# A change to a kernel

A Trainium2 kernel in raw Bass. Each change is traced through the code before it is run; then its result is given, and at the end why.

## The inputs

From the reference program:

~~~python
D_MODEL = 1024
BATCH = 1
SEQ = 256
DEPTH = 1
D_MIX = D_MODEL
D_CONV = D_MIX // 2
D_RET = D_MIX - D_CONV
N_RET_HEADS = 4
RET_HEAD_DIM = D_RET // N_RET_HEADS
CONV_WIDTH = 31
CHUNK = 128
D_FF = ((8 * D_MODEL // 3 + 255) // 256) * 256
D_PLE = 256
ROPE_BASE = 10000.0
EPS = 1e-6
D_IN = 2 * D_CONV + 4 * D_RET
DEPTH_2 = 2
GRID_W = 64
CTX_LEN = 256
N_MIXERS = 2
HEAD_DIM = 64
DA_HEADS = D_MODEL // (2 * HEAD_DIM)
NA_HEADS = D_MODEL // HEAD_DIM
NA_WIN_ROWS = 8
NA_WIN_COLS = 16
D_FF_2 = ((8 * D_MODEL + 3 * 256 - 1) // (3 * 256)) * 256
ROPE_THETA = 10000.0
Q_BLOCK = 128
_drawn_inputs = setup_inputs
def setup_inputs(seed=0):
    out = dict(first_inputs(seed))
    for name, value in second_inputs(seed + 1).items():
        if name != "x":
            out[name + "_2"] = value
    return out
def setup_inputs(seed=0):
    import zlib
    import numpy as np
    out = dict(_drawn_inputs(seed))
    spreads = {}
    factors = {'mix_pre_norm': 4.377,
     'conv_dw_b': 4.599,
     'conv_ln_w': 8.0,
     'conv_ln_b': 8.0,
     'mix_post_norm': 7.416,
     'ffn_pre_norm': 7.502,
     'ffn_post_norm': 8.0,
     'ple_post_norm': 8.0,
     'ada_b_2': 4.408,
     'norm_mix_2': 8.0,
     'norm_ffn_2': 5.067,
     'da_lambda_q1_2': 7.526,
     'da_lambda_k1_2': 8.0,
     'da_subln_2': 8.0,
     'na_rpb_2': 200.0,
     'norm_final_2': 23.274}
    for name, (base, spread) in spreads.items():
        noise = np.random.default_rng([zlib.crc32(name.encode()), seed]).standard_normal(out[name].shape)
        drawn = base * np.exp(spread * noise) if base else spread * noise
        out[name] = __import__('jax').numpy.asarray(drawn.astype(out[name].dtype))
    for name, factor in factors.items():
        out[name] = (out[name] * factor).astype(out[name].dtype)
    return out
~~~

## The kernel

This version passes the check below. Parts that the changes do not touch are left out, as marked.

~~~python
from contextlib import ExitStack
import numpy as np
import concourse.bass as bass
# ... lines 4 to 9 stand in the diff
P = 128
D = 1024
KT = D // P
SEQ = 256
NT = 2 * SEQ
# ... lines 15 to 17 left out
HALF = 4
UNIT = HALF * 256
SLOTS = 4
CONV_W = 31
CONV_T = 4
RET_H = 4
# ... lines 24 to 32 left out
        self.name, self.step0, self.steps, self.pair0 = name, step0, steps, pair0
        self.per_pair = 3 if name.startswith("dn") else 1
        self.body = 1 if name == "pp" else 2 * self.per_pair
        self.iters = steps // self.body
        self.pairs = 4 if name == "pp" else steps // self.per_pair
def plan():
    out, step, pair = {}, 0, 0
    for name, steps in PHASES:
# ... lines 41 to 44 left out
PH, STEPS = plan()
UNITS = 2 * STEPS
XL_COUNT = {"m0": 6 * KT, "f0": 8 * KT, "m1": 10 * KT, "f1": 11 * KT}
# ... lines 48 to 54 stand in the diff
    PAT[_n] = (_at, _w)
# ... lines 56 to 64 stand in the diff
            if name not in sems:
                sems[name] = ctx.enter_context(nc.semaphore(name))
            return sems[name]
# ... lines 68 to 73 left out
        def at(name, shape, offset, dt=F32):
            size = 4 * int(np.prod(shape[1:]))
            assert offset + size <= base + arena_bytes, (name, offset + size - base - arena_bytes)
            return nc.alloc_sbuf_tensor_at(name, shape, dt, offset=offset)
        def sb(name, shape, dt=F32):
            o = cursor[0]
            cursor[0] = (o + 4 * int(np.prod(shape[1:])) + 31) // 32 * 32
            return at(name, shape, o, dt)
# ... lines 82 to 84 left out
            def take(self, name, shape, dt=F32):
                o = self.o
                self.o = (o + 4 * int(np.prod(shape[1:])) + 31) // 32 * 32
                assert self.o <= self.end, (name, self.o - self.end)
                return at(name, shape, o, dt)
        h = sb("h", [P, KT, NT])
        xs_at = cursor[0]
        xh = sb("xh", [P, KT, NT], F32R)
        xl = sb("xl", [P, KT, NT], F32R)
        y = sb("y", [P, KT, NT])
        y_at = cursor[0] - 4 * KT * NT
# ... lines 96 to 99 left out
        prm = sb("prm", [P, NPAR])
        ones = sb("ones", [P, P])
        ident = sb("ident", [P, P])
        mod = sb("mod", [P, 2, 48, 2])
# ... lines 104 to 110 stand in the diff
        sq = at("sq", [P, KT, NT], xs_at)
        fh = {SEQ: at("fh1", [P, FT, SEQ], big_at, F32R), NT: at("fh2", [P, FT, NT], big_at, F32R)}
        fl = {SEQ: at("fl1", [P, FT, SEQ], big_at + 4 * FT * SEQ, F32R),
              NT: at("fl2", [P, FT, NT], big_at + 4 * FT * NT, F32R)}
# ... lines 115 to 120 left out
        cy = r.take("cy", [P, CONV_T, SEQ])
        sw = r.take("sw", [P, 8, SEQ])
        st = r.take("st", [P, RET_H, 384])
        on = r.take("on", [P, 2, RET_H, P])
# ... lines 125 to 132 stand in the diff
        pth = r.take("pth", [P, 2, SEQ], F32R)
        ptl = r.take("ptl", [P, 2, SEQ], F32R)
        ppo = r.take("ppo", [P, KT, SEQ])
# ... lines 136 to 148 stand in the diff
        q1 = r.take("q1", [P, KT, SEQ])
        k1 = r.take("k1", [P, KT, NT])
        v1 = r.take("v1", [P, 4, D])
# ... lines 152 to 159 left out
        ps = ctx.enter_context(nc.psum_tensor("ps", [P, 8, 512], F32))
        def par_ap(name, a=0, n=None):
            o, w = PAT[name]
            n = w - a if n is None else n
            return prm[:, o + a:o + a + n]
# ... lines 165 to 171 stand in the diff
            o, w = PAT[name]
            n = w - a if n is None else n
            return prm[:, o + a:o + a + n]
        def run(eng, ph, body, peel=0):
# ... lines 176 to 182 left out
        def pair_done(eng, ph, i, pair):
            eng.wait_ge(units_done, i * (2 * ph.body) + (2 * ph.step0 + 2 * ph.per_pair * (pair + 1) + SLOTS))
        def settled(eng):
            eng.wait_ge(S("x_in"), 16)
        class Link:
            def __init__(self, eng, name):
                self.eng, self.sem, self.n, self.off = eng, S(name), 0, 0
            def __call__(self, ins):
                self.n += 1
                ins.then_inc(self.sem, 1)
# ... lines 193 to 195 left out
            def end(self, iters):
                assert self.n - self.n0 == self.per, (self.n - self.n0, self.per)
                self.n, self.off = self.n0 + self.per * iters, 0
        block = ctx.enter_context(nc.Block())
        @block.sync
        def _(sp):
# ... lines 202 to 240 stand in the diff
        @block.gpsimd
        def _(pool):
            def low(u_, slot):
                pool.wait_ge(hi_ready, u_ + 1)
                nc.gpsimd.tensor_tensor(wl[:, slot, :, :], raw[:, slot, :, :], wh[:, slot, :, :].bitcast(F32),
                                        ALU.subtract).then_inc(lo_ready, 1)
            pool.sem_inc(lo_ready, SLOTS)
            nc.gpsimd.memset(eps[:], EPS).then_inc(S("consts"), 1)
# ... lines 249 to 255 left out
        def _(act):
            def high(u_, n, slot):
                act.wait_ge(landed[slot], n * 16)
                act.wait_ge(units_done, u_ + 1)
                nc.scalar.activation(wh[:, slot, :, :], raw[:, slot, :, :], ACT.Copy).then_inc(hi_ready, 1)
            def high_step(ph, i, j):
                for half in range(2):
# ... lines 263 to 265 left out
                    high(i * (2 * ph.body) + c, i * (2 * ph.body // SLOTS) + (c // SLOTS + 1), c % SLOTS)
            def stream_only(ph, peel=0):
                def body(i):
# ... lines 269 to 278 stand in the diff
            def split(sem, count0, src, n, scale=None):
                for k in range(KT):
                    act.wait_ge(S(sem), count0 + k + 1)
                    nc.scalar.activation(xh[:, k, 0:n], src[:, k, 0:n], ACT.Copy,
                                         scale=1.0 if scale is None else scale[:, k:k + 1]).then_inc(S("xh_ready"), 1)
            def split_shifted(count0, l, shift, n):
                for k in range(KT):
                    act.wait_ge(S("xr_ready"), count0 + k + 1)
                    for c in range(n // SEQ):
                        t = slice(c * SEQ, c * SEQ + SEQ)
# ... lines 289 to 297 stand in the diff
            nc.scalar.activation(lam4[:, 2:4], lam4[:, 0:2], ACT.Exp).then_inc(S("lam_exp"), 1)
            act.wait_ge(S("x_in"), 16)
# ... lines 300 to 303 left out
            act.wait_ge(bank_free, PH["in_v"].pair0 + 2)
# ... lines 305 to 308 left out
            nc.scalar.activation(u[:, 4:8, :], u[:, 4:8, :], ACT.Sigmoid).then_inc(S("sig_ready"), 1)
            nc.scalar.activation(u[:, 16:20, :], u[:, 16:20, :], ACT.Silu).then_inc(S("gate_ready"), 1)
# ... lines 311 to 321 left out
            for c in range(CONV_T):
                nc.scalar.activation(mix[:, c, :], cy[:, c, :], ACT.Silu, scale=par_ap("ln_w", c, 1),
                                     bias=par_ap("ln_b", c, 1)).then_inc(S("mix_conv"), 1)
            act.wait_ge(S("mix_conv"), CONV_T)
            split("mix_ret", 0, mix, SEQ)
            stream_only(PH["out"])
            act.wait_ge(bank_free, PH["gu"].pair0 + 2)
# ... lines 329 to 332 left out
            def gate_up(ph, n, f0):
                def body(i):
                    for j in range(2):
                        high_step(ph, i, j)
                        pair_done(act, ph, i, j)
                        act.wait_ge(S("f_lo"), i * 2 + (f0 + j + 1))
                        nc.scalar.activation(sil[:, j, 0:n], ps[:, 2 * j, 0:n], ACT.Silu).then_inc(S("silu_ready"), 1)
# ... lines 340 to 345 stand in the diff
            act.wait_ge(bank_free, PH["pp"].pair0 + 2)
            act.dma_start(ptf[:], pin).then_inc(S("p_in"), 16)
# ... lines 348 to 352 left out
            def gate_e(i):
                ph = PH["pg"]
                for j in range(2):
                    high_step(ph, i, j)
                    pair_done(act, ph, i, j)
# ... lines 358 to 363 stand in the diff
            act.wait_ge(S("h_ready"), 3 * KT)
            act.dma_start(rope[:], tab_rope).then_inc(S("rope_in"), 16)
            for l in range(2):
                norm(f"m{l}", h, NT)
                split_shifted((2 + 2 * l) * KT, l, 0, NT)
                stream_only(PH[f"q{l}"])
                if l == 1:
                    act.wait_ge(S("xl_ready"), XL_COUNT["m1"])
                    act.dma_start(mask[:], tab_mask).then_inc(S("mask_in"), 16)
# ... lines 373 to 380 left out
                if l == 0:
                    act.wait_ge(bank_free, PH["v0"].pair0 + 2)
                    for b in range(4):
                        src, dst = slice(32 * b, 32 * b + 32), slice(32 * (b ^ 1), 32 * (b ^ 1) + 32)
# ... lines 385 to 390 stand in the diff
                        for m in range(2):
                            act.wait_ge(S("s_max"), v + 1)
                            for t in range(1 if k3 < 2 else 2):
                                c = slice(0, 512) if k3 < 2 else slice(t * 256, t * 256 + 256)
                                nc.scalar.activation(e2[:, q, m, c], ps[:, 2 * q + m, c], ACT.Exp, scale=0.125,
                                                     bias=sm[:, q, 2 * t + m:2 * t + m + 1],
                                                     accum_out=sm[:, q, 4 + 2 * t + m:5 + 2 * t + m])\
                                    .then_inc(S("e_ready"), 2 if k3 < 2 else 1)
                    def probs(v, q):
                        act.wait_ge(S("pt_psum"), v + 3)
# ... lines 401 to 406 stand in the diff
                                act.wait_ge(S("s_ready"), i * 6 + (w + 3))
                                settled(act)
                                nc.scalar.activation(qkr[:, w // 3, :, SEQ:NT], qk[:, :, i * 2 + w // 3, SEQ:NT], ACT.Copy)\
# ... lines 410 to 414 left out
                    act.wait_ge(S("o_taken"), 2 + 3 * DA_H)
# ... lines 416 to 419 left out
                    nc.scalar.activation(ort[:], ort[:], ACT.Sqrt, scale=1.0 / P, bias=eps[:, 0:1]).then_inc(S("da_root"), 1)
# ... lines 421 to 426 left out
                else:
# ... lines 428 to 433 left out
                    with act.Fori(0, KT // 2) as i:
                        for w in range(8):
# ... lines 436 to 443 left out
                            nc.scalar.activation(e1[:, q, :], s1[:, q, :], ACT.Exp, bias=sm1[:, w % 4, 1:2],
                                                 accum_out=sm1[:, w % 4, 2:3]).then_inc(S("ne_ready"), 1)
# ... lines 446 to 462 left out
                act.wait_ge(bank_free, PH[f"dn{l}"].pair0 + PH[f"dn{l}"].pairs + 2)
            norm("final", h, SEQ)
        @block.tensor
        def _(pe):
            def unit_ready(ph, i, j, half):
                c = 2 * (ph.step0 + j) + half
                pe.wait_ge(lo_ready, i * (2 * ph.body) + (c + 1 + SLOTS))
                return c % SLOTS
            def banks_ready(ph, i, pair):
                pe.wait_ge(bank_free, i * 2 + (ph.pair0 + pair + 1))
            def three(o, wa, wb, xa, xb, start, stop):
# ... lines 474 to 490 stand in the diff
                        if j % ph.per_pair == 0:
                            banks_ready(ph, i, pair)
                        for half in range(2):
                            slot = unit_ready(ph, i, j, half)
                            k0 = 2 * HALF * (j % ph.per_pair) + HALF * half
                            for o in range(2):
                                c = slice(o * P, o * P + P)
                                for kk in range(min(HALF, ktiles - k0)):
                                    k = k0 + kk
# ... lines 500 to 507 stand in the diff
                    for j in range(2):
                        banks_ready(ph, i, j)
                        for half in range(2):
                            slot = unit_ready(ph, i, j, half)
                            for t in range(tiles):
                                o = ps[:, 2 * j + t // 2, (t % 2) * 256:(t % 2) * 256 + 256]
                                for kk in range(HALF):
# ... lines 515 to 519 left out
                                    mm = nc.tensor.matmul(o, xa, wl[:, slot, kk, :], start=False, stop=s1_,
                                                          skip_group_check=True)
                            mm.then_inc(units_done, 1)
                run(pe, ph, body)
            def norm_sum(name, n):
# ... lines 525 to 527 left out
                for k in range(KT):
                    if k % 2 == 0:
                        pe.wait_ge(S("sq_ready"), 4 * m + k // 2 + 1)
# ... lines 531 to 537 stand in the diff
            pe.wait_ge(S("tab_in"), 16)
            norm_sum("pre1", SEQ)
            pe.wait_ge(S("xl_ready"), KT)
            features(PH["in_f"], SEQ)
            tokens(PH["in_v"], 2)
            pe.wait_ge(S("ret_roped"), 1)
            pe.wait_ge(bank_free, PH["out"].pair0 + 2)
# ... lines 545 to 552 left out
            for hd in range(RET_H):
# ... lines 554 to 557 left out
                mm = nc.tensor.matmul(ps[:, 3, c], st[:, hd, 256:384], vb[:, 1, c], start=False, stop=True)
            mm.then_inc(S("ret_o"), 1)
            pe.wait_ge(S("ret_on"), 1)
            for hd in range(RET_H):
                for t in range(2):
                    mm = nc.tensor.transpose(ps[:, hd // 2, (hd % 2) * 256 + t * P:(hd % 2) * 256 + t * P + P],
                                             on[:, t, hd, :], ident[:])
            mm.then_inc(S("ret_t"), 1)
            pe.wait_ge(S("conv_tap"), CONV_T * CONV_W)
            for c in range(CONV_T):
                mm = nc.tensor.matmul(ps[:, 4, 0:SEQ], ones[:], cy[:, c, :], start=c == 0, stop=c == CONV_T - 1)
            mm.then_inc(S("ln_sum"), 1)
            pe.wait_ge(S("dev_sq"), 1)
            for c in range(CONV_T):
                mm = nc.tensor.matmul(ps[:, 5, 0:SEQ], ones[:], sq[:, c, 0:SEQ], start=c == 0, stop=c == CONV_T - 1)
            mm.then_inc(S("ln_sum"), 1)
            pe.wait_ge(S("xl_ready"), 2 * KT)
            features(PH["out"], SEQ)
# ... lines 576 to 584 stand in the diff
            ph = PH["pp"]
            pe.wait_ge(S("p_lo"), 1)
            slots = [unit_ready(ph, 0, 0, half) for half in range(2)]
            flat = [(wh[:, s, :, :].rearrange("p a b -> p (a b)"), wl[:, s, :, :].rearrange("p a b -> p (a b)")) for s in slots]
            for pair in range(4):
                pe.wait_ge(bank_free, ph.pair0 + pair + 1)
                for o in range(2 * pair, 2 * pair + 2):
                    for k in range(2):
                        mm = three(ps[:, 2 * (pair % 2) + o % 2, 0:SEQ], flat[k][0][:, o * P:o * P + P],
                                   flat[k][1][:, o * P:o * P + P], pth[:, k, :], ptl[:, k, :], k == 0, k == 1)
                if pair < 3:
                    mm.then_inc(S("pp_ready"), 1)
            mm.then_inc(units_done, 2)
            pe.wait_ge(S("xl_ready"), 4 * KT)
            features(PH["pg"], SEQ)
            norm_sum("ple1", SEQ)
            for l in range(2):
# ... lines 602 to 608 left out
                if l == 0:
                    def scores(v, hh, k3, q):
                        pe.wait_ge(S("e_ready"), v * 4 + 4)
                        for m in range(2):
                            rows = slice(64 * m, 64 * m + 64)
                            if k3 < 2:
                                mm = nc.tensor.matmul(ps[:, 2 * q + m, :], qkr[rows, hh, 0, k3 * P:k3 * P + P],
                                                      qkr[rows, hh, 1, :], start=True, stop=True)
                            else:
                                for t in range(2):
                                    mm = nc.tensor.matmul(ps[:, 2 * q + m, t * 256:t * 256 + 256],
# ... lines 620 to 655 left out
                else:
                    def nvalues(v, tile, hh, q):
                        pe.wait_ge(S("ne_ready"), v + 3)
                        pe.wait_ge(S("npt_ready"), v + 1)
                        for c in range(4):
                            mm = nc.tensor.transpose(ps[:, 4 + q, c * P:c * P + P], e1[:, q, c * P:c * P + P], ident[:])
# ... lines 662 to 664 left out
                        for c in range(4):
                            mm = nc.tensor.matmul(ps[:, 6 + q, 0:64], pt1[:, q, c, :],
                                                  v1[:, c, bass.ds(tile * P + hh * 64, 64)], start=c == 0, stop=c == 3)
                        mm.then_inc(S("npv_done"), 1)
                    with pe.Fori(0, KT // 2) as i:
                        for w in range(8):
# ... lines 671 to 675 left out
                            nc.tensor.matmul(ps[:, q, :], qks[rows, b, t * P:t * P + P], qks[rows, b, SEQ:],
                                             start=True, stop=True).then_inc(S("ns_ready"), 1)
# ... lines 678 to 681 left out
                    for t in range(2):
                        for b in range(2):
                            for hd in range(4):
                                c = (4 * b + hd) * P
                                mm = nc.tensor.transpose(ps[:, b + 2 * t, hd * P:hd * P + P], o1[:, t, c:c + P], ident[:])
                            mm.then_inc(S("no_t"), 1)
                    pe.wait_ge(S("nol_ready"), 4)
# ... lines 689 to 697 stand in the diff
        @block.vector
# ... lines 699 to 705 stand in the diff
            dve.wait_ge(S("prm_in"), 16)
            for m in range(2):
                V.tensor_tensor(y[:, m, 0:64], par_ap("lam", 128 * m, 64), par_ap("lam", 128 * m + 64, 64), ALU.mult)\
# ... lines 709 to 718 left out
            def scale_in(src, n, gain):
# ... lines 720 to 722 left out
                for k in range(KT):
                    xh_count[0] += 1
                    dve.wait_ge(S("xh_ready"), xh_count[0])
                    V.scalar_tensor_tensor(xl[:, k, 0:n], y[:, k, 0:n], gain[:, k:k + 1], xh[:, k, 0:n].bitcast(F32),
                                           ALU.mult, ALU.subtract).then_inc(S("xl_ready"), 1)
            def modulate(l, w, n):
                parts = [slice(c * SEQ, c * SEQ + SEQ) for c in range(n // SEQ)]
                for k in range(KT):
                    for c, t in enumerate(parts):
                        ins = V.scalar_tensor_tensor(y[:, k, t], h[:, k, t], gsc[:, l, w, k, c:c + 1], rstd[:, t],
                                                     ALU.mult, ALU.mult)
                    ins.then_inc(S("xr_ready"), 1)
                for k in range(KT):
                    for c, t in enumerate(parts):
                        xh_count[0] += 1
# ... lines 738 to 747 stand in the diff
                                           par_ap(name, l * KT, KT).unsqueeze(2).to_broadcast([P, KT, 2]),
                                           ALU.add, ALU.mult).then_inc(S("gsc_ready"), 1)
                dve.wait_ge(S("gsc_ready"), 2 * (l + 1))
            def low_of(src, n):
                for k in range(KT):
                    xh_count[0] += 1
                    dve.wait_ge(S("xh_ready"), xh_count[0])
                    V.tensor_tensor(xl[:, k, 0:n], src[:, k, 0:n], xh[:, k, 0:n].bitcast(F32), ALU.subtract)\
                        .then_inc(S("xl_ready"), 1)
            def add_normed(src, gain):
                for k in range(KT):
                    V.scalar_tensor_tensor(src[:, k, 0:SEQ], src[:, k, 0:SEQ], gain[:, k:k + 1], rstd[:, 0:SEQ],
                                           ALU.mult, ALU.mult).then_inc(S("post_scaled"), 1)
# ... lines 761 to 763 left out
                    V.tensor_tensor(h[:, k, 0:SEQ], h[:, k, 0:SEQ], src[:, k, 0:SEQ], ALU.add).then_inc(S("h_ready"), 1)
            post = [0]
# ... lines 766 to 771 stand in the diff
                            src = src.rearrange("p a (r c) -> p a r c", c=64)[:, :, :, ::-1]
                            to = to.rearrange("p a (r c) -> p a r c", c=64)
                        V.tensor_scalar(to, src, 1.0, None, ALU.mult).then_inc(bank_free, 1)
                run(dve, ph, body)
# ... lines 776 to 781 stand in the diff
                                        1.0, None, ALU.mult).then_inc(bank_free, 1)
                run(dve, ph, body)
            def take_gated(ph, n, l, w):
                def body(i):
                    for j in range(2):
                        pair_done(dve, ph, i, j)
                        for o in range(2):
                            for c in range(n // SEQ):
# ... lines 790 to 792 left out
                                hk = h[:, bass.ds(k, 1), t].rearrange("p a b -> p (a b)")
                                ins = V.scalar_tensor_tensor(hk, ps[:, 2 * j + o, t], g, hk, ALU.mult, ALU.add)
                        ins.then_inc(bank_free, 1)
                run(dve, ph, body)
# ... lines 797 to 802 stand in the diff
                        dve.wait_ge(S("f_hi"), i * 2 + (f0 + j + 1))
                        f1 = bass.ds(i * 2 + j, 1)
                        V.tensor_tensor(fl[n][:, f1, :].rearrange("p a b -> p (a b)"), ft[:, j, 0:n],
# ... lines 806 to 811 stand in the diff
            take_tokens(PH["in_v"], 2, vb)
            dve.wait_ge(S("ret_swap"), 32)
            dve.wait_ge(S("ret_in"), 32)
            V.tensor_tensor(u[:, 8:16, :], u[:, 8:16, :], rcs[:, 0:1, :].to_broadcast([P, 8, SEQ]), ALU.mult)
            link(V.tensor_tensor(sw[:], sw[:], rcs[:, 1:2, :].to_broadcast([P, 8, SEQ]), ALU.mult))
            V.tensor_tensor(u[:, 8:16, :], u[:, 8:16, :], sw[:], ALU.add).then_inc(S("ret_roped"), 1)
            for hd in range(RET_H):
                dve.wait_ge(S("ret_sc"), hd + 1)
                V.tensor_tensor(st[:, hd, :], ps[:, hd % 2, 0:384], dt_[:, hd, :], ALU.mult).then_inc(S("ret_s"), 1)
# ... lines 821 to 844 left out
            for c in range(CONV_T):
                ins = V.scalar_tensor_tensor(cy[:, c, :], ps[:, 4, 0:SEQ], -1.0 / 512, cy[:, c, :], ALU.mult, ALU.add)
# ... lines 847 to 873 left out
            def gated_e(i):
                ph = PH["pg"]
                for j in range(2):
                    dve.wait_ge(S("sigm_ready"), i * 2 + (j + 1))
                    pp2 = ppo[:, bass.ds(i * 4 + 2 * j, 2), :]
                    V.tensor_tensor(pp2, pp2, sil[:, j, :].rearrange("p (a b) -> p a b", a=2), ALU.mult).then_inc(bank_free, 1)
# ... lines 880 to 882 left out
            for l in range(2):
# ... lines 884 to 886 left out
                modulate(l, 0, NT)
                if l == 0:
                    take(PH["q0"], NT, qk[:, 0, :, :])
                    take(PH["k0"], NT, qk[:, 1, :, :])
# ... lines 891 to 896 stand in the diff
                        V.tensor_tensor(qkr[:, hh, :, 0:SEQ], qk[:, :, hd, 0:SEQ].rearrange("p m a b -> p m (a b)"),
                                        rope[:, 0:1, :].to_broadcast([P, 2, SEQ]), ALU.mult)
                        link(V.tensor_tensor(rtmp[:, hh, :, :], sww[:, :, hd, :].rearrange("p m a b -> p m (a b)"),
                                             rope[:, 1:2, :].to_broadcast([P, 2, SEQ]), ALU.mult))
                        V.tensor_tensor(qkr[:, hh, :, 0:SEQ], qkr[:, hh, :, 0:SEQ], rtmp[:, hh, :, :], ALU.add)\
                            .then_inc(S("qkr_ready"), 1)
                    def maxima(v, q, k3):
                        dve.wait_ge(S("s_ready"), v + 7)
                        src = ps[:, 2 * q:2 * q + 2, :]
                        if k3 < 2:
                            mx = sm[:, q, 12:14]
                            link(V.tensor_reduce(mx, src, AX_X, ALU.max))
                            V.tensor_scalar(sm[:, q, 0:2], mx, -0.125, None, ALU.mult).then_inc(S("s_max"), 1)
# ... lines 910 to 914 left out
                    def combine(v, q, k3):
# ... lines 916 to 920 left out
                        for t in range(tiles):
                            c = slice(0, 512) if k3 < 2 else slice(t * 256, t * 256 + 256)
                            ins = V.tensor_scalar(e2[:, q, 1, c], e2[:, q, 1, c], sm[:, q, 9 + 2 * t:10 + 2 * t], None, ALU.mult)
                        link(ins)
                        for t in range(tiles):
                            c = slice(0, 512) if k3 < 2 else slice(t * 256, t * 256 + 256)
                            ins = V.scalar_tensor_tensor(e2[:, q, 0, c], e2[:, q, 0, c], sm[:, q, 8 + 2 * t:9 + 2 * t],
# ... lines 928 to 1024 left out
def feature_tiles(v):
    return np.ascontiguousarray(v.T.reshape(-1, P, v.shape[0]).transpose(1, 0, 2))
# ... lines 1027 to 1033 left out
def shape_tables():
    f = np.float32
    tab = np.eye(P, dtype=f)
    log_g = np.log(1.0 - 2.0 ** (-5.0 - np.arange(RET_H)))
    i = np.arange(SEQ)
    ret = np.zeros((P, RET_H * 384 + 2 * SEQ), f)
# ... lines 1040 to 1051 left out
    half = np.concatenate([ar, ac, ar, ac])
# ... lines 1053 to 1064 left out
def kernel(**inputs):
# ... lines 1066 to 1074 left out
    for l in range(2):
# ... lines 1076 to 1078 left out
            q, k = q[:, axial_order()], k[:, axial_order()]
        parts += [tiles_of(q), tiles_of(k), tiles_of(v), tiles_of(g["da_wo_2" if l == 0 else "na_wo_2"][0])]
# ... lines 1081 to 1089 stand in the diff
            "ffn_pre": col(g["ffn_pre_norm"][0]), "ffn_post": col(g["ffn_post_norm"][0]),
# ... lines 1091 to 1102 stand in the diff
    for name in arrays:
        a = arrays[name] = np.ascontiguousarray(arrays[name])
# ... lines 1105 to 1110 left out
~~~

## The check

Each version is built for the chip and then run in the instruction-level simulator with its race detector on. The run must end, and the outputs must be finite and agree with the reference within bounds. A version can fail by a data race, a semaphore race, a deadlock, NaN or inf, wrong values, a read of memory that it has not written, or a refusal by the build. The simulator fills memory that was never written with NaN and refuses most reads of bytes that still belong to an earlier tile. The race detector takes semaphore waits and drains, with what follows from them, as order. Queue order serves between TensorE's matmuls and transposes, except in the row-tile case below; on another engine it does not order a compute instruction's write after an earlier compute instruction's read, whatever the distance. It also counts as data races, when nothing orders them, two engines on one PSUM bank and 32-partition quadrant, reads included; two matmuls from different row tiles of one tiling mode into one bank and quadrant; and two Pool instructions in which different Q7 cores both read or both write the same 16 partitions, the cores being counted from each operand's start partition. A wait on an engine's compute instruction covers its earlier compute instructions. Most reads of SBUF or PSUM bytes last written under another tensor's name are refused, padding included.

## Change 1, to the kernel above

~~~diff
--- before.py
+++ after.py
@@ -4,6 +4,7 @@
 from concourse import mybir
 F32 = mybir.dt.float32
 F32R = mybir.dt.float32r
+BF16 = mybir.dt.bfloat16
 ALU = mybir.AluOpType
 ACT = mybir.ActivationFunctionType
 AX_X = mybir.AxisListType.X
@@ -48,7 +49,7 @@
 NORMS = ["pre1", "post1", "fpre1", "fpost1", "ple1", "m0", "f0", "m1", "f1", "final"]
 PCOLS = [("mix_pre", KT), ("mix_post", KT), ("ffn_pre", KT), ("ffn_post", KT), ("ple_post", KT), ("final", KT),
          ("n_mix", 2 * KT), ("n_ffn", 2 * KT), ("ada_b", 96), ("conv_w", CONV_T * CONV_W), ("conv_b", CONV_T),
-         ("ln_w", CONV_T), ("ln_b", CONV_T), ("cond", 2 * KT), ("subln", 1), ("lam", 256)]
+         ("ln_w", CONV_T), ("ln_b", CONV_T), ("subln", 1), ("lam", 256)]
 PAT = {}
 _at = 0
 for _n, _w in PCOLS:
@@ -56,9 +57,20 @@
     _at += _w
 NPAR = _at
 ADA_UNITS = 6 * D // P
-ADA_SLOTS = (4, 2)
-ADA_WOVEN = 4
-def build(nc, wall, wada, xin, pin, par, tab, tab_ret, tab_rope, tab_mask, rpb, out):
+ADA_SLOTS = 4
+ADA_WOVEN = {}
+_at = 0
+for _n, _per, _slots in (("in_f", 1, 2), ("gu", 1, 2), ("dn", 4, 4), ("q0", 4, 4), ("k0", 4, 4), ("v0", 4, 4)):
+    ADA_WOVEN[_n] = (_per, _slots, _at)
+    _at += _per * PH[_n].pairs
+assert _at == 2 * ADA_UNITS and ADA_WOVEN["q0"][2] == ADA_UNITS
+def slot_tenants(name, s):
+    n = 0
+    for other, (per, slots, _) in ADA_WOVEN.items():
+        if other == name:
+            return n
+        n += per * PH[other].pairs // slots if s < slots else 0
+def build(nc, wall, wada, cond, xin, pin, par, tab, tab_ret, tab_rope, tab_mask, rpb, out):
     with ExitStack() as ctx:
         sems = {}
         def S(name):
@@ -104,7 +116,7 @@
         gsc = sb("gsc", [P, 2, 2, KT, 2])
         lam4 = sb("lam4", [P, 8])
         eps = sb("eps", [P, 1])
-        csf = sb("csf", [P, KT, 2])
+        idle = sb("idle", [P, 1])
         big_at = cursor[0]
         BIG = 4 * FT * NT * 2
         assert big_at + BIG <= base + arena_bytes, big_at + BIG - base - arena_bytes
@@ -125,8 +137,10 @@
         dt_ = r.take("dt_", [P, RET_H, 384])
         rcs = r.take("rcs", [P, 2, SEQ])
         ssq = r.take("ssq", [P, 8])
-        ada_ring = [r.take("ada_ring0", [P, ADA_SLOTS[0], KT, P]),
-                    at("ada_ring1", [P, ADA_SLOTS[1], KT, P], y_at + 16 * NT)]
+        csb = at("csb", [P, 2, D], big_at + BIG - 4 * D * (ADA_SLOTS + 2))
+        ada = at("ada", [P, ADA_SLOTS, D], big_at + BIG - 4 * D * ADA_SLOTS)
+        unread = nc.alloc_sbuf_tensor_at("unread", [P, 2, D], BF16, offset=big_at + BIG - 4 * D * (ADA_SLOTS + 3))
+        assert r.o <= big_at + BIG - 4 * D * (ADA_SLOTS + 3)
         mix = at("mix", [P, KT, SEQ], y_at)
         r = Region(big_at, BIG)
         ptf = r.take("ptf", [P, 2, SEQ])
@@ -136,13 +150,13 @@
         r = Region(big_at, BIG)
         qk = r.take("qk", [P, 2, KT, NT])
         vv = r.take("vv", [P, 4, D])
+        rope = r.take("rope", [P, 2, SEQ])
         e2 = r.take("e2", [P, 2, 2, 512])
         pt = r.take("pt", [P, 2, 4, P])
         rtmp = r.take("rtmp", [P, 2, 2, SEQ])
         qkr = r.take("qkr", [P, 2, 2, NT])
         sm = r.take("sm", [P, 2, 16])
         ort = r.take("ort", [P, 4, DA_H])
-        rope = r.take("rope", [P, 2, SEQ])
         sww = at("sww", [P, 2, KT, SEQ], y_at)
         osq = at("osq", [P, 4, DA_H, P], y_at)
         r = Region(big_at, BIG)
@@ -165,7 +179,7 @@
         landed = [S(f"landed{k}") for k in range(SLOTS)]
         hi_ready, lo_ready = S("hi_ready"), S("lo_ready")
         units_done = S("units_done")
-        ada_landed = [S(f"ada_landed{k}") for k in range(ADA_SLOTS[0])]
+        ada_landed = [S(f"ada_landed{k}") for k in range(ADA_SLOTS)]
         ada_used = S("ada_used")
         bank_free = S("bank_free")
         def par_ap(name, a=0, n=None):
@@ -202,39 +216,37 @@
             def load(u_, slot):
                 sp.wait_ge(lo_ready, u_ + 1)
                 sp.dma_start(raw[:, slot, :, :], wall[u_, :, :, :]).then_inc(landed[slot], 16)
-            def stream(u0, u1, ada=None):
-                with sp.Fori(0, (u1 - u0) // SLOTS) as i:
-                    for s in range(SLOTS):
-                        load(i * SLOTS + (u0 + s), (u0 + s) % SLOTS)
-                    if ada == 1:
-                        sp.wait_ge(S("xl_ready"), XL_COUNT["f0"])
-                    if ada is not None:
-                        for s in range(ADA_WOVEN):
-                            load_ada(ada, i, s)
-                for u_ in range(u0 + (u1 - u0) // SLOTS * SLOTS, u1):
+            def load_ada(name, i, s):
+                per, slots, a0 = ADA_WOVEN[name]
+                n = 2 * per
+                sp.wait_ge(ada_used, a0 + ADA_SLOTS)
+                sp.wait_ge(ada_used, i * n + (a0 + s + 1 + ADA_SLOTS - slots))
+                sp.dma_start(ada[:, s % slots, :], wada[i * n + (a0 + s), :, :]).then_inc(ada_landed[s % slots], 16)
+            def stream(u0, u1, name=None):
+                n = SLOTS if name is None else 4 * PH[name].per_pair
+                a = 0 if name is None else 2 * ADA_WOVEN[name][0]
+                with sp.Fori(0, (u1 - u0) // n) as i:
+                    for s in range(n):
+                        load(i * n + (u0 + s), (u0 + s) % SLOTS)
+                        for s_ in range(s * a // n, (s + 1) * a // n):
+                            load_ada(name, i, s_)
+                for u_ in range(u0 + (u1 - u0) // n * n, u1):
                     load(u_, u_ % SLOTS)
-            def load_ada(l, i, s):
-                slots = ADA_SLOTS[l]
-                sp.wait_ge(ada_used, i * ADA_WOVEN + (s + l * ADA_UNITS + ADA_SLOTS[0] - slots + 1))
-                sp.dma_start(ada_ring[l][:, s % slots, :, :], wada[i * ADA_WOVEN + (l * ADA_UNITS + s), :, :, :])\
-                    .then_inc(ada_landed[s % slots], 16)
-            def feed(u0, l, name):
-                ph = PH[name]
-                stream(u0, 2 * ph.step0)
-                stream(2 * ph.step0, 2 * (ph.step0 + ph.steps), l)
-                for s in range(ADA_UNITS - ADA_WOVEN * ph.iters):
-                    load_ada(l, ph.iters, s)
-                return 2 * (ph.step0 + ph.steps)
             sp.dma_start(h[:], xin).then_inc(S("x_in"), 16)
             sp.dma_start(prm[:], par).then_inc(S("prm_in"), 16)
-            for s in range(SLOTS):
-                load(s, s)
+            sp.dma_start(csb[:], bass.AP(cond.tensor, 0, [[0, P], [D, 2], [1, D]])).then_inc(S("cond_in"), 16)
             sp.dma_start(ident[:], tab).then_inc(S("tab_in"), 16)
             sp.dma_start(dt_[:], tab_ret[:, 0:RET_H * 384].rearrange("p (a b) -> p a b", a=RET_H))\
                 .then_inc(S("ret_in"), 16)
             sp.dma_start(rcs[:], tab_ret[:, RET_H * 384:].rearrange("p (a b) -> p a b", a=2))\
                 .then_inc(S("ret_in"), 16)
-            stream(feed(feed(SLOTS, 0, "gu"), 1, "gu0"), UNITS)
+            at_ = 0
+            for name in ADA_WOVEN:
+                if at_ < 2 * PH[name].step0:
+                    stream(at_, 2 * PH[name].step0)
+                at_ = 2 * (PH[name].step0 + PH[name].steps)
+                stream(2 * PH[name].step0, at_, name)
+            stream(at_, UNITS)
             sp.wait_ge(S("final_ready"), KT)
             sp.dma_start(out, y[:, :, 0:SEQ]).then_inc(S("stored"), 16)
             sp.wait_ge(S("stored"), 16)
@@ -269,10 +281,13 @@
                     for j in range(ph.body):
                         high_step(ph, i, j)
                 run(act, ph, body, peel)
+            def preload(func):
+                nc.scalar.activation(idle[:], eps[:], func)
             def norm(name, src, n):
                 for k in range(0, KT, 2):
                     nc.scalar.activation(sq[:, k:k + 2, 0:n], src[:, k:k + 2, 0:n], ACT.Square)\
                         .then_inc(S("sq_ready"), 1)
+                preload(ACT.Sqrt)
                 act.wait_ge(S("sum_ready"), NORMS.index(name) + 1)
                 nc.scalar.activation(rstd[:, 0:n], ps[:, 4, 0:n], ACT.Sqrt, scale=1.0 / D, bias=eps[:, 0:1])\
                     .then_inc(S("root_ready"), 1)
@@ -289,9 +304,8 @@
                         nc.scalar.activation(xh[:, k, t], y[:, k, t], ACT.Identity,
                                              bias=mod[:, l, 8 * shift + k, c:c + 1]).then_inc(S("xh_ready"), 1)
             act.sem_inc(S("ne_ready"), 2)
-            act.wait_ge(S("prm_in"), 16)
-            nc.scalar.activation(csf[:], par_ap("cond").rearrange("p (t c) -> p t c", c=2), ACT.Silu)\
-                .then_inc(S("cond_ready"), 1)
+            act.wait_ge(S("cond_in"), 16)
+            nc.scalar.activation(csb[:], csb[:], ACT.Silu).then_inc(S("cond_ready"), 1)
             for u_ in range(2):
                 high(u_, 1, u_)
             act.wait_ge(S("lam_dot"), 1)
@@ -340,6 +354,7 @@
                         act.wait_ge(bank_free, i * 2 + (ph.pair0 + j + 3))
                         settled(act)
                         nc.scalar.activation(fh[n][:, i * 2 + j, :], ft[:, j, 0:n], ACT.Copy).then_inc(S("f_hi"), 1)
+                preload(ACT.Silu)
                 run(act, ph, body)
             gate_up(PH["gu"], SEQ, 0)
             stream_only(PH["dn"])
@@ -358,6 +373,7 @@
                     act.wait_ge(bank_free, i * 2 + (ph.pair0 + j + 1))
                     nc.scalar.activation(sil[:, j, :].rearrange("p (a b) -> p a b", a=2),
                                          ps[:, 2 * j:2 * j + 2, 0:SEQ], ACT.Sigmoid).then_inc(S("sigm_ready"), 1)
+            preload(ACT.Sigmoid)
             run(act, PH["pg"], gate_e)
             act.wait_ge(bank_free, PH["q0"].pair0 + 2)
             norm("ple1", ppo, SEQ)
@@ -385,6 +401,7 @@
                         for m in range(2):
                             act.dma_start(sww[dst, m, :, :], qk[src, m, :, 0:SEQ]).then_inc(S("swap_in"), 16)
                 stream_only(PH[f"v{l}"])
+                preload(ACT.Exp)
                 if l == 0:
                     def exps(v, q, k3):
                         act.wait_ge(S("pt_psum"), v + 1)
@@ -401,6 +418,7 @@
                         act.wait_ge(S("pv_done"), v + 1)
                         nc.scalar.activation(pt[:, q, :, :], ps[:, 4 + q, :].rearrange("p (a b) -> p a b", a=4), ACT.Copy)\
                             .then_inc(S("pt_ready"), 1)
+                    act.wait_ge(bank_free, PH["wo0"].pair0 + 2)
                     with act.Fori(0, DA_H // 2) as i:
                         for w in range(6):
                             if w % 3 == 0:
@@ -474,17 +492,7 @@
                 nc.tensor.matmul(o, wa, xa, start=start, stop=False)
                 nc.tensor.matmul(o, wa, xb, start=False, stop=False)
                 return nc.tensor.matmul(o, wb, xa, start=False, stop=stop)
-            def condition(l, i, s):
-                slots = ADA_SLOTS[l]
-                pe.wait_ge(ada_landed[s % slots], i * (16 * ADA_WOVEN // slots) + 16 * (s // slots + 1 + l * ADA_UNITS // ADA_SLOTS[0]))
-                for k in range(KT):
-                    mm = nc.tensor.matmul(ps[:, 7, bass.ds(i * (2 * ADA_WOVEN) + 2 * s, 2)], ada_ring[l][:, s % slots, k, :],
-                                          csf[:, k, :], start=k == 0, stop=k == KT - 1)
-                mm.then_inc(ada_used, 1)
-            def condition_rest(l, ph):
-                for s in range(ADA_UNITS - ADA_WOVEN * ph.iters):
-                    condition(l, ph.iters, s)
-            def features(ph, n, a=xh, b=xl, ktiles=KT, ada=None):
+            def features(ph, n, a=xh, b=xl, ktiles=KT):
                 def body(i):
                     for j in range(ph.body):
                         pair = j // ph.per_pair
@@ -500,8 +508,6 @@
                                     mm = three(ps[:, 2 * pair + o, 0:n], wh[:, slot, kk, c], wl[:, slot, kk, c],
                                                a[:, k, 0:n], b[:, k, 0:n], k == 0, k == ktiles - 1)
                             mm.then_inc(units_done, 1)
-                            if ada is not None:
-                                condition(ada, i, 2 * j + half)
                 run(pe, ph, body)
             def tokens(ph, tiles):
                 def body(i):
@@ -531,7 +537,7 @@
                     mm = nc.tensor.matmul(ps[:, 4, 0:n], ones[:], sq[:, k, 0:n], start=k == 0, stop=k == KT - 1)
                 mm.then_inc(S("sum_ready"), 1)
             pe.sem_inc(units_done, SLOTS)
-            for name, n in (("ada_used", ADA_SLOTS[0]), ("s_ready", 6), ("pt_psum", 2), ("pv_done", 2), ("ns_ready", 8),
+            for name, n in (("s_ready", 6), ("pt_psum", 2), ("pv_done", 2), ("ns_ready", 8),
                             ("npt_psum", 2), ("npv_done", 2)):
                 pe.sem_inc(S(name), n)
             pe.wait_ge(S("consts"), 2)
@@ -576,9 +582,7 @@
             norm_sum("post1", SEQ)
             norm_sum("fpre1", SEQ)
             pe.wait_ge(S("xl_ready"), 3 * KT)
-            pe.wait_ge(S("cond_ready"), 1)
-            features(PH["gu"], SEQ, ada=0)
-            condition_rest(0, PH["gu"])
+            features(PH["gu"], SEQ)
             pe.wait_ge(S("f_lo"), 2 + FT)
             features(PH["dn"], SEQ, fh[SEQ], fl[SEQ], FT)
             norm_sum("fpost1", SEQ)
@@ -689,9 +693,7 @@
                 features(PH[f"wo{l}"], n)
                 norm_sum(f"f{l}", n)
                 pe.wait_ge(S("xl_ready"), XL_COUNT[f"f{l}"])
-                features(PH[f"gu{l}"], n, ada=1 if l == 0 else None)
-                if l == 0:
-                    condition_rest(1, PH["gu0"])
+                features(PH[f"gu{l}"], n)
                 pe.wait_ge(S("f_lo"), 2 + FT * (l + 2))
                 features(PH[f"dn{l}"], n, fh[n], fl[n], FT)
             norm_sum("final", SEQ)
@@ -699,7 +701,7 @@
         def _(dve):
             link = Link(dve, "dve_link")
             V = nc.vector
-            for name, n in (("bank_free", 2), ("f_lo", 2), ("e_ready", 8), ("pt_ready", 2), ("o_taken", 2),
+            for name, n in (("ada_used", ADA_SLOTS), ("bank_free", 2), ("f_lo", 2), ("e_ready", 8), ("pt_ready", 2), ("o_taken", 2),
                             ("npt_ready", 2), ("no_taken", 2), ("ns_taken", 2)):
                 dve.sem_inc(S(name), n)
             V.memset(up[:, :, 0:CONV_W - 1], 0.0)
@@ -738,10 +740,24 @@
                         dve.wait_ge(S("xh_ready"), xh_count[0])
                         V.scalar_tensor_tensor(xl[:, k, t], y[:, k, t], mod[:, l, 24 * w + k, c:c + 1],
                                                xh[:, k, t].bitcast(F32), ALU.add, ALU.subtract).then_inc(S("xl_ready"), 1)
+            def condition(ph, i, j):
+                if ph.name not in ADA_WOVEN:
+                    return
+                per, slots, a0 = ADA_WOVEN[ph.name]
+                for s in range(per * j, per * j + per):
+                    l, first = a0 // ADA_UNITS, a0 % ADA_UNITS
+                    dve.wait_ge(ada_landed[s % slots],
+                                i * (16 * 2 * per // slots) + 16 * (slot_tenants(ph.name, s % slots) + s // slots + 1))
+                    for c in range(2):
+                        dve.wait_ge(ada_used, i * (2 * per) + (a0 + s + ADA_SLOTS))
+                        ins = V.scalar_tensor_tensor(unread[:, c, :], ada[:, s % slots, :], 1.0, csb[:, c, :],
+                                                     ALU.mult, ALU.mult,
+                                                     accum_out=mod[:, l, bass.ds(i * (2 * per) + (first + s), 1), c])
+                    ins.then_inc(ada_used, 1)
             def modulation(l):
-                dve.wait_ge(ada_used, (l + 1) * ADA_UNITS + ADA_SLOTS[0])
+                dve.wait_ge(ada_used, (l + 1) * ADA_UNITS + ADA_SLOTS)
                 bias_ = par_ap("ada_b", l * ADA_UNITS, ADA_UNITS)
-                link(V.tensor_tensor(mod[:, l, :, :], ps[:, 7, 0:2 * ADA_UNITS].rearrange("p (t c) -> p t c", c=2),
+                link(V.tensor_tensor(mod[:, l, :, :], mod[:, l, :, :],
                                      bias_.unsqueeze(2).to_broadcast([P, ADA_UNITS, 2]), ALU.add))
                 for w, name in enumerate(("n_mix", "n_ffn")):
                     V.scalar_tensor_tensor(gsc[:, l, w, :, :], mod[:, l, 8 + 24 * w:16 + 24 * w, :], 1.0,
@@ -766,6 +782,7 @@
             def take(ph, n, dst, falling=False):
                 def body(i):
                     for j in range(2):
+                        condition(ph, i, j)
                         pair_done(dve, ph, i, j)
                         src, to = ps[:, 2 * j:2 * j + 2, 0:n], dst[:, bass.ds(i * 4 + 2 * j, 2), 0:n]
                         if falling:
@@ -776,6 +793,7 @@
             def take_tokens(ph, tiles, dst):
                 def body(i):
                     for j in range(2):
+                        condition(ph, i, j)
                         pair_done(dve, ph, i, j)
                         V.tensor_scalar(dst[:, :, bass.ds(i * 512 + 256 * j, 256)],
                                         ps[:, 2 * j:2 * j + tiles // 2, :].rearrange("p a (b c) -> p (a b) c", b=2),
@@ -797,6 +815,7 @@
             def gate_up(ph, n, f0):
                 def body(i):
                     for j in range(2):
+                        condition(ph, i, j)
                         dve.wait_ge(S("f_lo"), i * 2 + (f0 + j + 1))
                         dve.wait_ge(S("silu_ready"), i * 2 + (f0 + j + 1))
                         V.tensor_tensor(ft[:, j, 0:n], sil[:, j, 0:n], ps[:, 2 * j + 1, 0:n], ALU.mult).then_inc(bank_free, 1)
@@ -806,6 +825,7 @@
                                         fh[n][:, f1, :].rearrange("p a b -> p (a b)").bitcast(F32),
                                         ALU.subtract).then_inc(S("f_lo"), 1)
                 run(dve, ph, body)
+            dve.wait_ge(S("cond_ready"), 1)
             recip("pre1", SEQ)
             scale_in(h, SEQ, par_ap("mix_pre"))
             take(PH["in_f"], SEQ, u)
@@ -891,6 +911,7 @@
                     take_tokens(PH["v0"], 4, vv)
                     dve.wait_ge(S("rope_in"), 16)
                     dve.wait_ge(S("swap_in"), 8 * 16)
+                    dve.wait_ge(bank_free, PH["wo0"].pair0 + 2)
                     def roped(i, hh):
                         dve.wait_ge(S("s_ready"), i * 6 + (3 * hh + 3))
                         hd = bass.ds(i * 2 + hh, 1)
@@ -1081,9 +1102,9 @@
         gu = g["ffn_w_gate_up_2"][l]
         parts += [gate_up_tiles(gu[:, :FF], gu[:, FF:]), down_tiles(g["ffn_w_down_2"][l])]
     wall = np.concatenate(parts)
-    wada = g["ada_w_2"].reshape(2, KT, P, ADA_UNITS, P).transpose(0, 3, 2, 1, 4).reshape(2 * ADA_UNITS, P, KT, P)
+    wada = g["ada_w_2"].transpose(0, 2, 1).reshape(2 * ADA_UNITS, P, D)
     col = lambda v: v.reshape(-1, P).T
-    cond = np.stack([col(g["c_2"][0]), col(g["c_ctx_2"])], axis=2).reshape(P, 2 * KT)
+    cond = np.stack([g["c_2"][0], g["c_ctx_2"]])
     conv_w = g["conv_dw_w"][0].T.reshape(CONV_T, P, CONV_W).transpose(1, 0, 2).reshape(P, -1)
     lam = np.concatenate([g["da_lambda_q1_2"][0], g["da_lambda_k1_2"][0], g["da_lambda_q2_2"][0], g["da_lambda_k2_2"][0]])
     vals = {"mix_pre": col(g["mix_pre_norm"][0]), "mix_post": col(g["mix_post_norm"][0]),
@@ -1091,12 +1112,12 @@
             "ple_post": col(g["ple_post_norm"][0]), "final": col(g["norm_final_2"]),
             "n_mix": col(g["norm_mix_2"].reshape(-1)), "n_ffn": col(g["norm_ffn_2"].reshape(-1)),
             "ada_b": col(g["ada_b_2"].reshape(-1)), "conv_w": conv_w, "conv_b": col(g["conv_dw_b"][0]),
-            "ln_w": col(g["conv_ln_w"][0]), "ln_b": col(g["conv_ln_b"][0]), "cond": cond,
+            "ln_w": col(g["conv_ln_w"][0]), "ln_b": col(g["conv_ln_b"][0]),
             "subln": g["da_subln_2"][0].reshape(P, 1), "lam": np.broadcast_to(lam, (P, 256))}
     par = np.concatenate([vals[name] for name, _ in PCOLS], axis=1)
     tab, ret, rope_, mask_ = shape_tables()
     xin = feature_tiles(np.concatenate([g["x"][0], g["ctx_2"][0]], axis=0))
-    arrays = {"wall": wall, "wada": wada, "xin": xin, "pin": feature_tiles(g["p"][0, 0]), "par": par, "tab": tab, "tab_ret": ret,
+    arrays = {"wall": wall, "wada": wada, "cond": cond, "xin": xin, "pin": feature_tiles(g["p"][0, 0]), "par": par, "tab": tab, "tab_ret": ret,
               "tab_rope": rope_, "tab_mask": mask_, "rpb": g["na_rpb_2"][0]}
     nc = _bacc.Bacc("TRN2", target_bir_lowering=False, num_devices=1)
     args = []
~~~

### Trace

**Step 1. Hunks in order.**
- Header: adds `BF16`.
- `PCOLS`: drops `cond`. `ADA_SLOTS` becomes 4, `ADA_WOVEN` becomes a table, `slot_tenants` is added, and `build` takes `cond`.
- SBUF: `csf` is replaced by `idle`. `csb`, `ada` and `unread` sit at the tail of the big region, and both ada rings go. `rope` moves ahead of `e2`.
- SP: new `load_ada` and `stream`, a new `csb` DMA, and loads 0 to 3 are no longer issued apart.
- ACT: waits `cond_in` instead of `prm_in`, applies Silu to `csb` in place, gains `preload`, and waits on `bank_free` before the DA loop.
- PE: conditioning matmuls (PSUM bank 7) and the `ada_used` seed are removed.
- DVE: seeds `ada_used`, gains `condition` in `take`, `take_tokens` and `gate_up`, changes `modulation`, and waits `cond_ready` and later `bank_free`.
- Host: `wada` and `cond` get new layouts.

**Step 2. Are the unit counts consistent?** `in_f` fills 20 tiles, so 10 pairs. `gu` has 22 pairs. `dn` has 4 pairs times 4, so 16. That gives 10+22+16 = 48, and q0, k0, v0 add 16 each to reach 96. Both asserted sums hold.

**Step 3. Space and overlap in the tail.** With FT = 22, `BIG = 4 * FT * NT * 2` is 90112. `unread` starts at 90112−28672 = 61440, `csb` at 65536, `ada` at 73728. `unread` holds 2·1024 BF16, 4096 bytes, which is exactly its gap.

`fh1` and `fl1` end at 45056, and the PLE region is small. In the DA region, `qk` ends at 32768, `vv` at 49152, `rope` at 51200, `e2` at 59392, `pt` at 63488, `rtmp` at 67584 and `qkr` at 75776. So `pt`, `rtmp`, `qkr`, `sm` and `ort` overlap the conditioning buffers.

Can they be written while `v0` still conditions? DVE waits `bank_free, PH["wo0"].pair0 + 2` before `roped`, and ACT has the same wait before its Fori. The last v0 drain follows the last `condition` on DVE, so that wait covers it.

For the mixer region the printed takes plus likely `u`, `vb` and `up` come to roughly 59904 against 61440. Lines 115 to 120 are left out, so this total cannot be formed exactly.

**Step 4. Slot protocol.** For a unit U, `load_ada` waits for U+1+4−slots, so unit U−slots has been consumed. For in_f, i=0, s=0 the first wait is 0+4, which DVE's `sem_inc` of 4 meets, and the second is 3. At i=2, s=1 (U=5) it waits 8, so units 0 to 3 are consumed and slot 1's tenant 3 is gone. At the last trip, i=4, s=1 (U=9), it waits 12, so units 0 to 7 are consumed.

The landed value for in_f at i=2, s=1 is 2·16+16·(0+0+1) = 48, the third tenant of slot 1. For gu, `slot_tenants` gives 10//2 = 5, so the first wait is 96. For dn slots 0 and 1 have 5+11 = 16 tenants, slots 2 and 3 have none, and each trip adds 32. Each slot has one DMA outstanding at a time, as the Trainium skill's DMA page asks.

**Step 5. Can SP and DVE block each other?** In q0, n=4 and a=8, so ada units 4 and 5 follow weight load 2 of the trip. They need units 0 and 1 consumed, and those need the previous trip's pairs drained, whose weights are already loaded. In dn, unit 4 goes at s=7 and needs unit 0 of the same trip, which again needs only the previous trip's drains. At a phase change all earlier units must be used. The last `condition` of gu needs only pair 20 drained, and those weights are in. No cycle appears.

**Step 6. DVE accumulation.** Each `scalar_tensor_tensor` reads `ada` and `csb`, both SBUF fp32, writes `unread`, and puts its accumulator in a [P,1] column of `mod`. The wait `a0 + s + ADA_SLOTS` holds back a second writing of `unread[:, c]` until the previous unit's c=1 instruction completes, which covers c=0. The vector page treats an accumulator output as two instructions, and the increment rides on the op itself. `modulation` waits 52 (or 100) before reading `mod`. Whether the builder accepts this accumulator with a BF16 main output is not stated in the Trainium skill; the accumulator itself is fp32.

Host layout: `wada[unit, p, d]` is the weight of output unit·128+p, and `csb` holds silu(c) along d, so the sum is right.

**Step 7. Removed `prm_in` wait on ACT.** ACT still reads `prm` as scales. It waits `lam_dot` first, and DVE produces that after `dve.wait_ge(S("prm_in"), 16)`. The ordering survives.

**Step 8. `preload`.** It runs `nc.scalar.activation(idle[:], eps[:], func)`. Who writes `eps`? Pool does: `nc.gpsimd.memset(eps[:], EPS).then_inc(S("consts"), 1)`. Formerly the first ACT read of `eps` was the root in `norm`, after `act.wait_ge(S("sum_ready"), ...)`. PE adds to that only after `pe.wait_ge(S("consts"), 2)`, so the memset was covered. The new `preload(ACT.Sqrt)` stands before that wait.

Does an earlier ACT wait cover the memset? Each in turn:
- `cond_in` and `x_in` are SP DMAs with no Pool wait before them.
- `high(0)` and `high(1)` wait on `landed`. Those loads wait `lo_ready` for 1 and 2, met by `pool.sem_inc(lo_ready, SLOTS)`, which precedes the memset on Pool.
- `units_done` for 1 and 2 is met by PE's `sem_inc` of SLOTS, ahead of PE's `consts` wait.
- `lam_dot` comes from DVE; its printed start waits only `prm_in`.

A load that needs `low(0)` is unit 4 (lo_ready 5), and ACT waits on it only later, since `norm("pre1")` must run before PE can use any weights. So no printed edge runs from the memset to this read. Lines 300 to 303, 709 to 718 and 249 to 255 are left out; a wait on `consts` there is not shown, and the earlier code did not need one.

**Step 9. `idle` itself.** Successive preloads overwrite `idle` with nothing attached. Between them ACT waits on DVE results that follow `root_ready`, `silu_ready`, `sigm_ready`, `e_ready` or `ne_ready`, so the writes are ordered. Later preloads read an `eps` already covered through `sum_ready`.

**Step 10. Weighing.** Slots, counts, overlaps and host layout close. What remains is the first `preload(ACT.Sqrt)` of `pre1`, reading `eps` with no order after Pool's memset. The memset comes early, so the value is probably present when read and NaN is unlikely; `idle` is never read anyway. The race detector needs only the missing order. The forecast is a data race on `eps` between Pool and ACT, with the unseen lines of ACT's start as the main doubt.

Verdict before the run: it fails with a data race (chance of passing: 22 in 100).

### Result

The version passed the check.

## Why change 1 passed

A near version failed with a data race:

~~~text
RaceCondition: Single-core race (core 0)
WRITE(qkr_96) without proper synchronization with prior op READ(csb_82) which is DVE instruction #560, but this WRITE is only synchronized with DVE instructions through #559.
Prior Instruction I-7581 : DVE TensorScalarPtr out=[dt.bfloat16@unread_84_set:[[2048, 128], [1, 1024]], dt.float32@mod_60_set:R[DVE_tmp_7579][[192, 128], [2, 1]]] in=[dt.float32@ada_83_set+3072:[[4096, 128], [1, 1024]], 1, dt.float32@csb_82_set:[[2048, 128], [1, 1024]]] op0=AluOpType.mult reverse0=False op1=AluOpType.mult reverse1=False apply_transpose=False is_tensor_scalar_addr=False is_scalar_tensor_tensor=True is_tensor_tensor_scan=False negate_second_output=False 
[cut]
~~~

From that version to this one:

~~~diff
--- before.py
+++ after.py
@@ -912,4 +912,5 @@
                     dve.wait_ge(S("rope_in"), 16)
                     dve.wait_ge(S("swap_in"), 8 * 16)
+                    dve.wait_ge(bank_free, PH["wo0"].pair0 + 2)
                     def roped(i, hh):
                         dve.wait_ge(S("s_ready"), i * 6 + (3 * hh + 3))
~~~

The place most likely to break is the overlap in the big region. `csb` spans bytes 65536 to 73728 and `qkr` 67584 to 75776, so `roped` overwrites `csb` after the `v0` conditions have read it. Both are DVE work, and by the check's rule queue order on DVE does not order a write after an earlier read.

The line that keeps it right is `dve.wait_ge(bank_free, PH["wo0"].pair0 + 2)`. The last `take_tokens` drain of `v0` follows the last `condition`, and its increment is needed to reach that count. A wait on it covers the earlier DVE instructions.

The near version lacks only that line. Its message names a write of `qkr_96` against DVE instruction #560, a `condition` op reading `csb_82` at its start and `ada_83` at +3072: the c=0 op on slot 3, likely of the last unit. The c=1 op's own `ada_used` wait covers only the previous unit, which fits "through #559". The `s_ready` wait in `roped` is met early by the seed of 6 and orders nothing here. The writer's engine is cut; likely it is DVE's first `roped` write, since ACT keeps its own `bank_free` wait.

On a chip. No chip run of this version is shown, and a pass in the simulator leaves that open.

The trace in hindsight. The forecast was wrong at step 8. It took `nc.scalar.activation(idle[:], eps[:], func)` to be unordered after Pool's memset because no printed edge joins them. The printed lines do not settle that point, and the pass shows the checker reports no race there; what orders it is not shown. The trace treated an edge it could not see as absent, and gave that more weight than the risk it could follow to the end.

Step 3 had already reached the real place. It listed `rtmp` and `qkr` over the conditioning buffers and closed them with the right waits. It did not say that the DVE wait is needed for DVE's own earlier reads, and step 10 dropped the matter into "overlaps". The printed pair, `accum_out` ops reading `csb` and then `V.tensor_tensor(qkr[:, hh, :, 0:SEQ], ...)`, showed it as the riskiest new access. The counts in steps 4 and 5 recount correctly.

To carry over. When a change places buffers over bytes that a later phase reuses, look for a semaphore wait between the last read and the first overwrite even when both are on DVE. An edge merely not seen among omitted lines is weak ground for forecasting a race.
